# A change to a kernel

A Trainium2 kernel in Tile for eight cores. Each change is traced through the code before it is run; then its result is given, and at the end why.

## The inputs

From the reference program:

~~~python
D_MODEL = 1024
BATCH = 1
SEQ = 1024
DEPTH = 2
N_A = DEPTH // 2
N_B = DEPTH - N_A
N_HEADS = 16
HEAD_DIM = D_MODEL // N_HEADS
CONV_W = 31
FFN_DIM = 2816
FFN_CONV_W = 3
PLE_DIM = 256
Q_BLOCK = 128
LN_EPS = 1e-5
DN_ALPHA = (2.0 * DEPTH) ** 0.25
DN_BETA = (8.0 * DEPTH) ** -0.25
kernel_name = "yoco_conformer_stickbreaking_hybrid"
_drawn_inputs = setup_float32
def setup_float32(seed: int = 0) -> dict:
    key = jax.random.key(0)
    ks = jax.random.split(key, 32)
    D, F = D_MODEL, FFN_DIM
    def nrm(k, shape, scale):
        return jax.random.normal(k, shape, jnp.float32) * scale
    return {
        "x": nrm(ks[0], (BATCH, SEQ, D), 1.0),
        "p": nrm(ks[1], (DEPTH, BATCH, SEQ, PLE_DIM), 1.0),
        "a_pw1_w": nrm(ks[2], (N_A, D, 2 * D), D ** -0.5),
        "a_pw1_b": nrm(ks[3], (N_A, 2 * D), 0.02),
        "a_dw_w": nrm(ks[4], (N_A, CONV_W, D), CONV_W ** -0.5),
        "a_dw_b": nrm(ks[5], (N_A, D), 0.02),
        "a_ln_g": 1.0 + nrm(ks[6], (N_A, D), 0.02),
        "a_ln_b": nrm(ks[7], (N_A, D), 0.02),
        "a_pw2_w": nrm(ks[8], (N_A, D, D), D ** -0.5 * DN_BETA),
        "a_pw2_b": nrm(ks[9], (N_A, D), 0.02),
        "b_wq": nrm(ks[10], (N_B, D, D), D ** -0.5),
        "kv_wk": nrm(ks[11], (D, D), D ** -0.5),
        "kv_wv": nrm(ks[12], (D, D), D ** -0.5 * DN_BETA),
        "b_wo": nrm(ks[13], (N_B, D, D), D ** -0.5 * DN_BETA),
        "ln_mix_g": 1.0 + nrm(ks[14], (DEPTH, D), 0.02),
        "ln_mix_b": nrm(ks[15], (DEPTH, D), 0.02),
        "ffn_w_up": nrm(ks[16], (DEPTH, D, F), D ** -0.5),
        "ffn_w_gate": nrm(ks[17], (DEPTH, D, F), D ** -0.5),
        "ffn_conv_w": nrm(ks[18], (DEPTH, FFN_CONV_W, F), FFN_CONV_W ** -0.5),
        "ffn_conv_b": nrm(ks[19], (DEPTH, F), 0.02),
        "ffn_w_down": nrm(ks[20], (DEPTH, F, D), F ** -0.5 * DN_BETA),
        "ple_w_gate": nrm(ks[21], (DEPTH, D, D), D ** -0.5),
        "ple_w_proj": nrm(ks[22], (DEPTH, PLE_DIM, D), PLE_DIM ** -0.5 * DN_BETA),
        "ln_ffn_g": 1.0 + nrm(ks[23], (DEPTH, D), 0.02),
        "ln_ffn_b": nrm(ks[24], (DEPTH, D), 0.02),
    }
def setup_float32(seed=0):
    import zlib
    import numpy as np
    out = dict(_drawn_inputs(seed))
    spreads = {}
    factors = {'a_pw1_b': 8.0,
     'a_dw_b': 6.757,
     'a_ln_g': 62.629,
     'a_ln_b': 66.828,
     'a_pw2_b': 23.549,
     'ffn_conv_b': 8.0}
    for name, (base, spread) in spreads.items():
        noise = np.random.default_rng([zlib.crc32(name.encode()), seed]).standard_normal(out[name].shape)
        drawn = base * np.exp(spread * noise) if base else spread * noise
        out[name] = __import__('jax').numpy.asarray(drawn.astype(out[name].dtype))
    for name, factor in factors.items():
        out[name] = (out[name] * factor).astype(out[name].dtype)
    return out
def setup_inputs():
    return {k: jnp.asarray(v).astype(jnp.bfloat16) for k, v in setup_float32(0).items()}
~~~

## The kernel

This version passes the check below. Parts that the changes do not touch are left out, as marked.

~~~python
import numpy as np
import ml_dtypes
import concourse.bass as bass
from concourse import mybir
BF = mybir.dt.bfloat16
F32 = mybir.dt.float32
F16 = mybir.dt.float16
ACTF = mybir.ActivationFunctionType
OP = mybir.AluOpType
ALPHA = float((2.0 * 2) ** 0.25)
EPS = 1e-5
MASKV = -60000.0
# ... lines 13 to 29 left out
def _constants():
    i = np.arange(128)
    ident = np.eye(128)
# ... lines 33 to 43 left out
def kernel(tc, ins, outs):
    nc = tc.nc
    G8 = [list(range(8))]
# ... lines 47 to 50 left out
    pid_sp = nc.sync.partition_id()
    pid_pl = nc.gpsimd.partition_id()
# ... lines 53 to 59 left out
    ):
        def big(name):
            return PS.tile([128, 2, 512], F32, name=name, tag="big", bufs=3)
        def sm(name):
            return PS.tile([128, 512], F32, name=name, tag="sm", bufs=2)
# ... lines 65 to 67 left out
        def sync_dep(ins, on):
            tc.add_manual_dep(
                ins.ins, on.ins.name, mybir.DependencyInfo(mybir.DependencyClass.Sync, mybir.DependencyReason.DATA)
            )
        bulk = []
        def load(out_ap, in_ap, after=None):
            d = nc.sync.dma_start(out=out_ap, in_=in_ap)
            if after is not None:
                sync_dep(d, after)
            if len(bulk) >= 3:
                sync_dep(d, bulk[-3])
            bulk.append(d)
        def load_xtok(h, q):
# ... lines 81 to 84 left out
            o = h * 512 + q * 256
            nc.sync.dma_start(out=t[:], in_=ins["x"][0, o:o + 256, :].rearrange("(a p) d -> p a d", p=128))
            return t
        x_tok = {}
# ... lines 89 to 98 stand in the diff
        x_tok[0, 1] = load_xtok(0, 1)
        for s in (1, 0):
            nc.sync.dma_start(out=pw1[:, :, s, :], in_=pw1src[:, :, s, bass.ds(pid_sp * 128, 128)])
        x_tok[1, 0] = load_xtok(1, 0)
        x_tok[1, 1] = load_xtok(1, 1)
        ident = cb[:, 0, :]
# ... lines 105 to 109 left out
        meanf = cf[:, 128:256]
        neghalf = cf[:, 256:320]
        epsf = cf[:, 320:322]
        onesf = cf[:, 322:450]
# ... lines 114 to 130 stand in the diff
            psb = ps[:].bitcast(BF)
            nc.tensor.transpose(psb[:, 0:128], rows[:], ident)
            nc.vector.tensor_copy(vT[:, c0:c0 + n], psb[:, 0:n])
        vtrans(vrow, 0, 34)
# ... lines 135 to 145 left out
        PT = 24
        diag = U2.tile([128, PT, 128], BF, name="diag", offset=8192)
        for k in range(PT):
            nc.vector.tensor_scalar(diag[:, k, :], ident, vT[:, k:k + 1], None, OP.mult)
        HGO = 8192 + PT * 256
# ... lines 151 to 167 stand in the diff
            t = P.tile([128, 3, 512], BF, name=f"hsend{h}")
            nc.gpsimd.memset(t[96:128, 2, :], 0.0)
            hsend.append(t)
        vrow2 = P.tile([128, 128], BF, name="vrow2")
        nc.vector.memset(vrow2[:], 0.0)
        nc.gpsimd.dma_start(out=vrow2[24:32, :], in_=ins["a_ln_g"][0].rearrange("(k p) -> k p", p=128))
        nc.gpsimd.dma_start(out=vrow2[32:40, :], in_=ins["a_ln_b"][0].rearrange("(k p) -> k p", p=128))
        for m in range(3):
            r0 = m * 6
            nc.gpsimd.dma_start(
                out=vrow2[r0:r0 + 6, 0:MW[m]],
                in_=ins["ffn_conv_w"].rearrange("l k f -> (l k) f")[:, m * 128:m * 128 + MW[m]],
            )
            r1 = 18 + m * 2
            nc.gpsimd.dma_start(out=vrow2[r1:r1 + 2, 0:MW[m]], in_=ins["ffn_conv_b"][:, m * 128:m * 128 + MW[m]])
        def load_sq(name, src, tag, after=None):
            t = P.tile([128, 8, D], BF, name=name, tag=tag)
            v = src.rearrange("(k p) n -> p k n", p=128)
# ... lines 186 to 213 stand in the diff
        def load_ug(l, after=None):
            t = P.tile([128, 8, 2, FS], BF, name=f"wug{l}", tag="wug")
            for i, nm in enumerate(("ffn_w_gate", "ffn_w_up")):
                v = ins[nm][l].rearrange("(k p) f -> p k f", p=128)
# ... lines 218 to 228 stand in the diff
                t = U.tile([128, 3, D], BF, name=f"wd{l}_{R}", offset=R * 6144)
                base = R * FS
                load(
                    t[:, 0:2, :], ins["ffn_w_down"][l, base:base + 256, :].rearrange("(m p) n -> p m n", p=128),
                    after if R == rs[0] else None,
                )
# ... lines 235 to 247 stand in the diff
            t = P.tile([128, 512], F32, name=f"r0{h}", tag="r", bufs=2)
            nc.gpsimd.tensor_scalar(t[:], xres[h][:], ALPHA, None, OP.mult)
            nc.gpsimd.tensor_tensor(t[:], t[:], pw2b[:], OP.add)
            r0.append(t)
        convps = {}
        def conv_dve(h):
            acc = U2.tile([128, 512], F32, name=f"acc{h}", tag="acc", bufs=2, offset=0)
            for k in range(PT, TAPS):
                o = 512 * h + k + 2
                if k == PT:
                    nc.vector.tensor_scalar(acc[:], hg[:, o:o + 512], vT[:, k:k + 1], dwb, OP.mult, OP.add)
                else:
                    nc.vector.scalar_tensor_tensor(
# ... lines 261 to 276 stand in the diff
            for k in range(8):
                i = nc.tensor.matmul(pm[:, 0:64], meanw, src[:, k, :], start=(k == 0), stop=(k == 7))
                ev = ev or i
            for k in range(8):
# ... lines 281 to 286 stand in the diff
            nc.vector.tensor_copy(mu[:], pm[:, 0:64])
            pv = P.tile([64, 2], F32, name=f"cpv{h}", tag="cpv")
            nc.vector.tensor_copy(pv[:], pm[0:64, 64:66])
            v = P.tile([64, 1], F32, name=f"cvv{h}", tag="cvv")
            nc.vector.scalar_tensor_tensor(v[:], pv[:, 0:1], pv[:, 0:1], pv[:, 1:2], op0=OP.mult, op1=OP.subtract)
            vi = nc.vector.tensor_scalar(v[:], v[:], -1.0, EPS, OP.mult, OP.add)
            rs = P.tile([64, 1], F32, name=f"crs{h}", tag="crs")
            nc.gpsimd.tensor_tensor(rs[:], v[:], neghalf[0:64, 0:1], OP.pow)
            dg = P.tile([64, 64], F32, name=f"cdg{h}", tag="cdg")
# ... lines 296 to 302 stand in the diff
            for q in range(2):
                nc.vector.tensor_tensor(
                    xr[:, q * 4:q * 4 + 4], xc[:, q * 4:q * 4 + 4],
                    pm[:, 128:192].unsqueeze(1).to_broadcast([128, 4, 64]), OP.mult,
# ... lines 307 to 320 stand in the diff
            mv = P.tile([128, 2], F32, name=f"mv{nm}", tag="mv", bufs=2)
            nc.vector.bn_aggr(mv[:], st[:])
            yield
            pp = sm(f"pp{nm}")
            nc.tensor.matmul(pp[:, 0:2], onesf, epsf, start=True, stop=False)
            nc.tensor.matmul(pp[:, 0:2], pairf, mv[:], start=False, stop=True)
            pv = P.tile([128, 2], F32, name=f"pv{nm}", tag="pv", bufs=2)
            nc.vector.tensor_copy(pv[:], pp[:, 0:2])
            dm = P.tile([128, 1], F32, name=f"dm{nm}", tag="dm", bufs=2)
            nc.vector.tensor_tensor(dm[:], mv[:, 0:1], pv[:, 0:1], OP.subtract)
            v = P.tile([128, 1], F32, name=f"v{nm}", tag="v", bufs=2)
            vi = nc.vector.scalar_tensor_tensor(v[:], dm[:], dm[:], pv[:, 1:2], op0=OP.mult, op1=OP.add)
            rs = P.tile([128, 1], F32, name=f"rs{nm}", tag="rs", bufs=2)
            nc.gpsimd.tensor_tensor(rs[:], v[:], neghalf[:, 0:1], OP.pow)
            yg = P.tile([128, 512], F32, name=f"yg{nm}", tag="yg", bufs=2)
            with tc.issue_after(vi.ins):
                nc.vector.scalar_tensor_tensor(yg[:], y[:], pv[:, 0:1], bc[gname][:, l, :], op0=OP.subtract, op1=OP.mult)
            xo = P.tile([128, 512], BF, name=f"xo{nm}", tag="xo", bufs=4)
            for q in range(2):
                nc.vector.scalar_tensor_tensor(
                    xo[:, q * 256:q * 256 + 256], yg[:, q * 256:q * 256 + 256], rs[:],
                    bc[bname][:, l, q * 256:q * 256 + 256], op0=OP.mult, op1=OP.add,
                )
            xos[nm] = xo
            yield
        xos = {}
        def to_T(nm, xo, h):
            ps = sm(f"tr{nm}")
            psb = ps[:].bitcast(BF)[:, 0:512].rearrange("p (f a t) -> p f a t", f=4, a=2)
            for f in range(4):
                nc.tensor.transpose(psb[:, f].rearrange("p a t -> p (a t)"), xo[:, f * 128:(f + 1) * 128], ident)
            xt = P.tile([128, 8, 64], BF, name=f"xt{nm}", tag=f"xt{h}", bufs=2)
            dst = xt[:].rearrange("p (a f) t -> p f a t", a=2)
            nc.vector.tensor_copy(dst, psb)
            return xt
        def allgather(cc, sem, dst, src):
            inc = cc.remote_dma_broadcast_einops(dst[:], src[:], remote_sem=sem, repeat="R p k t -> S p k (R t)")
            cc.wait_inc(sem, inc, acquire=[dst[:]])
        def a2a(cc, sem, dst, src):
            inc = cc.remote_dma_broadcast_einops(
                dst[:], src[:], remote_sem=sem, rearrange="R p (S t) -> S p R t", sizes={"t": 64}
            )
            cc.wait_inc(sem, inc, acquire=[dst[:]])
# ... lines 364 to 375 stand in the diff
            nc.vector.tensor_scalar(t0[0:M], Gt[0:M, m, c0 - 2:c0 + 510], cw(l, 0, m), cbias(l, m), OP.mult, OP.add)
            t1 = U2.tile([128, 512], BF, name=f"t1_{l}{h}{m}", tag="t1", bufs=2, offset=6400 + 2048)
            nc.vector.scalar_tensor_tensor(
                t1[0:M], Gt[0:M, m, c0 - 1:c0 + 511], cw(l, 1, m), t0[0:M], op0=OP.mult, op1=OP.add
            )
            t2 = U2.tile([128, 512], BF, name=f"t2_{l}{h}{m}", tag="t2", bufs=2, offset=6400 + 4096)
            nc.vector.scalar_tensor_tensor(
                t2[0:M], Gt[0:M, m, c0:c0 + 512], cw(l, 2, m), t1[0:M], op0=OP.mult, op1=OP.add
            )
# ... lines 385 to 391 stand in the diff
            return Gt
        def a2a_h(cc, sem, HT, h):
            inc = cc.remote_dma_broadcast_einops(
                HT[:].rearrange("p r m t -> p (r m) t"), hsend[h][:], remote_sem=sem,
                rearrange="R p m (S t) -> S p (R m) t", sizes={"t": 64},
            )
            cc.wait_inc(sem, inc, acquire=[HT[:]])
        pT = P.tile([128, 2, 2, 128], BF, name="pT")
        def make_pT():
            for l in range(2):
                ps = sm(f"pT{l}")
                psb = ps[:].bitcast(BF)[:, 0:256].rearrange("p (k t) -> p k t", k=2)
                for k in range(2):
                    nc.tensor.transpose(psb[:, k, :], ptok[:, l, k * 128:(k + 1) * 128], ident)
                nc.vector.tensor_copy(pT[:, l], psb)
        def ple_r(l, h, xt, xo, plg, plp):
# ... lines 408 to 430 stand in the diff
                        nc.tensor.matmul(
# ... lines 432 to 493 stand in the diff
            wo = load_sq("wo", ins["b_wo"][0], "wsq")
        HT = [P.tile([128, 8, 3, 64], BF, name=f"HT0{h}", tag=f"HT{h}") for h in range(2)]
# ... lines 496 to 523 stand in the diff
                t = U.tile(shape, dt, name=name, offset=uo[0])
                uo[0] += (n + 63) // 64 * 64
                return t
            QT = ut([128, 1024], BF, "QT")
            KT = ut([128, 1024], BF, "KT")
# ... lines 529 to 533 left out
            WB0 = WB + 8 * 2048
            def qk(h):
                ps = big(f"qk{h}")
# ... lines 537 to 547 stand in the diff
                    for k in range(8):
                        nc.tensor.matmul(
# ... lines 550 to 569 stand in the diff
                S = [None]
                def z_step(J):
                    c0 = max(0, 128 * J - 512 * h)
                    z = big(f"z{h}{J}")
                    for e in range(2):
                        nc.tensor.matmul(
                            z[:, e, c0:512], KT[e * 64:e * 64 + 64, J * 128:(J + 1) * 128],
                            QT[e * 64:e * 64 + 64, 512 * h + c0:512 * h + 512], start=True, stop=False,
                            skip_group_check=True,
                        )
                    if 128 * J >= 512 * h:
                        for e in range(2):
                            nc.tensor.matmul(z[:, e, c0:c0 + 128], ident, maskt, start=False, stop=False, skip_group_check=True)
# ... lines 583 to 585 left out
                def n_step(J):
                    c0 = max(0, 128 * J - 512 * h)
# ... lines 588 to 590 left out
                    z, sp = zs[J], sps[J]
                    Sp = S[0]
                    for e in range(2):
                        nc.tensor.matmul(z[:, e, c0:512], negl, sp[:, e, c0:512], start=False, stop=Sp is None, skip_group_check=True)
                    if Sp is not None:
                        for e in range(2):
                            nc.tensor.matmul(z[:, e, cs:512], negone, Sp[:, e, cs:512], start=False, stop=True, skip_group_check=True)
                    if J > 0:
                        Sn = U.tile([128, 2, 512], BF, name=f"S{h}{J}", tag="S", bufs=2, offset=SB)
                        if Sp is None:
                            nc.vector.tensor_copy(Sn[:, :, c0:512], sp[:, :, c0:512])
                        else:
                            if diagb:
# ... lines 604 to 618 stand in the diff
                        z_step(J - 2)
                    late()
                    yield
            at = {}
            def attn_av(h):
                nj = 4 * (h + 1)
                av = sm(f"av{h}")
# ... lines 626 to 632 stand in the diff
                            start=(J == 0), stop=(J == nj - 1), skip_group_check=True,
                        )
                    yield
# ... lines 636 to 691 stand in the diff
            s = cc.sems
            def finish(h):
                inc = cc.remote_dma_broadcast_einops(OUT[h][:], xo[h][:], remote_sem=s[2 + h], repeat="R p f -> S p R f")
                cc.wait_inc(s[2 + h], inc, acquire=[OUT[h][:]])
                for nh in range(2):
                    nc.sync.dma_start(
# ... lines 698 to 722 stand in the diff
~~~

## The check

Each version is built for the chip and then run in the instruction-level simulator with its race detector on. The run must end, and the outputs must be finite and agree with the reference within bounds. A version can fail by a data race, a semaphore race, a deadlock, NaN or inf, wrong values, a read of memory that it has not written, or a refusal by the build. The simulator fills memory that was never written with NaN and refuses most reads of bytes that still belong to an earlier tile. Tile gives a tile its slot at its first write; tiles of one tag take their slots in the order in which the code first writes them, while other ready work may be reordered; a deadlock over slots is found when the kernel is built.

## Change 1, to the kernel above

~~~diff
--- before.py
+++ after.py
@@ -89,10 +89,10 @@
         x_tok[0, 0] = load_xtok(0, 0)
         vrow = P.tile([128, 128], BF, name="vrow")
         nc.vector.memset(vrow[:], 0.0)
-        nc.sync.dma_start(out=vrow[0:31, :], in_=ins["a_dw_w"][0])
-        nc.sync.dma_start(out=vrow[31:32, :], in_=ins["a_dw_b"][:, :])
-        nc.sync.dma_start(
-            out=vrow[32:34, :], in_=ins["a_pw1_b"][0].rearrange("(s n) -> s n", s=2)[:, bass.ds(pid_sp * 128, 128)]
+        nc.scalar.dma_start(out=vrow[0:31, :], in_=ins["a_dw_w"][0])
+        nc.scalar.dma_start(out=vrow[31:32, :], in_=ins["a_dw_b"][:, :])
+        nc.gpsimd.dma_start(
+            out=vrow[32:34, :], in_=ins["a_pw1_b"][0].rearrange("(s n) -> s n", s=2)[:, bass.ds(pid_pl * 128, 128)]
         )
         pw1 = U.tile([128, 8, 2, 128], BF, name="pw1", offset=36864)
         pw1src = ins["a_pw1_w"][0].rearrange("(k p) (s n) -> p k s n", p=128, s=2)
@@ -114,17 +114,23 @@
         x0T = []
         def load_xT(h):
             xT = P.tile([128, 8, 512], BF, name=f"x0T{h}", tag=f"XA{h}")
+            last = []
             for q in range(2):
                 ps = big(f"xtr{h}{q}")
-                psb = ps[:].bitcast(BF).rearrange("p a b -> p (a b)").rearrange("p (a k t) -> p k a t", a=2, k=8)
-                for a in range(2):
-                    for k in range(8):
-                        nc.tensor.transpose(psb[:, k, a, :], x_tok[h, q][:, a, k * 128:(k + 1) * 128], ident)
-                dst = xT[:, :, q * 256:(q + 1) * 256].rearrange("p k (a t) -> p k a t", a=2)
-                nc.vector.tensor_copy(dst[:, :, 0, :], psb[:, :, 0, :])
-                nc.scalar.copy(dst[:, :, 1, :], psb[:, :, 1, :])
+                psb = ps[:].bitcast(BF).rearrange("p b n -> p (b n)").rearrange("p (g k a t) -> p g k a t", g=2, k=4, a=2)
+                dst = xT[:, :, q * 256:(q + 1) * 256].rearrange("p (g k) (a t) -> p g k a t", g=2, a=2)
+                for g in range(2):
+                    for k in range(4):
+                        kk = g * 4 + k
+                        for a in range(2):
+                            nc.tensor.transpose(psb[:, g, k, a, :], x_tok[h, q][:, a, kk * 128:(kk + 1) * 128], ident)
+                    if g == 0:
+                        last.append(nc.vector.tensor_copy(dst[:, g], psb[:, g]))
+                    else:
+                        nc.scalar.copy(dst[:, g], psb[:, g])
             x0T.append(xT)
-        load_xT(0)
+            return last[-1]
+        ev_x0 = load_xT(0)
         vT = P.tile([128, 80], F32, name="vT")
         def vtrans(rows, c0, n):
             ps = sm(f"vps{c0}")
@@ -151,17 +157,26 @@
         hg = U2.tile([128, 32 + 1024], BF, name="hg", offset=HGO)
         nc.vector.memset(hg[:, 0:32], 0.0)
         SGO = HGO + 2112
+        def run(gen, n=None):
+            while n is None or n > 0:
+                if next(gen, done) is done:
+                    return
+                if n is not None:
+                    n -= 1
+        done = object()
         def glu(h):
             ps = big(f"glu{h}")
             for s in (1, 0):
                 for k in range(8):
                     nc.tensor.matmul(ps[:, s, :], pw1[:, k, s, :], x0T[h][:, k, :], start=(k == 0), stop=(k == 7))
+                    if k == 3 or (s == 1 and k == 7):
+                        yield
             sg = U2.tile([128, 512], BF, name=f"sg{h}", tag="sg", offset=SGO)
             nc.scalar.activation(sg[:], ps[:, 1, :], ACTF.Sigmoid, bias=bg)
             nc.vector.scalar_tensor_tensor(
                 hg[:, 32 + 512 * h:32 + 512 * h + 512], ps[:, 0, :], ba, sg[:], op0=OP.add, op1=OP.mult
             )
-        glu(0)
+        run(glu(0))
         load_xT(1)
         hsend = []
         for h in range(2):
@@ -186,28 +201,31 @@
             for q in range(4):
                 load(t[:, 2 * q:2 * q + 2, :], v[:, 2 * q:2 * q + 2, :], after if q == 0 else None)
             return t
-        pw2 = load_sq("pw2", ins["a_pw2_w"][0], "wsq")
         nc.sync.dma_start(out=cb[:, 1:5, :].rearrange("p a b -> p (a b)"), in_=cb_d[:, 128:640])
         nc.sync.dma_start(out=cf[:], in_=cf_d[:, :])
+        pw2 = load_sq("pw2", ins["a_pw2_w"][0], "wsq")
+        plg = load_sq("plg0", ins["ple_w_gate"][0], "plg")
         pw2b = U.tile([128, 512], BF, name="pw2b", offset=30720)
         for nh in range(2):
-            nc.sync.dma_start(
+            d = nc.gpsimd.dma_start(
                 out=pw2b[nh * 64:nh * 64 + 64, :], in_=ins["a_pw2_b"][0, nh * 512:nh * 512 + 512].partition_broadcast(64)
             )
+            if nh == 0:
+                sync_dep(d, ev_x0)
         xres = []
         for h in range(2):
             t = U.tile([128, 512], BF, name=f"xres{h}", offset=31744 + 1024 * h)
             for nh in range(2):
-                nc.sync.dma_start(
+                nc.gpsimd.dma_start(
                     out=t[nh * 64:nh * 64 + 64, :],
-                    in_=ins["x"][0, bass.ds(pid_sp * 64 + h * 512, 64), nh * 512:nh * 512 + 512],
+                    in_=ins["x"][0, bass.ds(pid_pl * 64 + h * 512, 64), nh * 512:nh * 512 + 512],
                 )
             xres.append(t)
         bc = {}
-        def load_bc(nm):
+        def load_bc(nm, eng=None):
             t = P.tile([128, 2, 512], BF, name=f"bc_{nm}")
             for nh in range(2):
-                nc.sync.dma_start(
+                (eng or nc.sync).dma_start(
                     out=t[nh * 64:nh * 64 + 64], in_=ins[nm][:, nh * 512:nh * 512 + 512].partition_broadcast(64)
                 )
             bc[nm] = t
@@ -218,11 +236,10 @@
                 for q in range(2):
                     load(t[:, 4 * q:4 * q + 4, i, :], v[:, 4 * q:4 * q + 4, :], after if i + q == 0 else None)
             return t
-        def load_ple(l, after=None):
-            g = load_sq(f"plg{l}", ins["ple_w_gate"][l], "plg", after)
+        def load_plp(l):
             pj = P.tile([128, 2, D], BF, name=f"plp{l}", tag="plp")
             load(pj[:], ins["ple_w_proj"][l].rearrange("(k p) n -> p k n", p=128))
-            return g, pj
+            return pj
         def load_wd(l, rs, after=None):
             ts = []
             for R in rs:
@@ -235,13 +252,13 @@
                 load(t[0:96, 2, :], ins["ffn_w_down"][l, base + 256:base + FS, :])
                 ts.append(t)
             return ts
-        load_bc("ln_mix_g")
-        load_bc("ln_mix_b")
+        load_bc("ln_mix_g", nc.gpsimd)
+        load_bc("ln_mix_b", nc.gpsimd)
         ptok = U.tile([128, 2, 256], BF, name="ptok", offset=33792)
         for h in range(2):
-            nc.sync.dma_start(
+            nc.gpsimd.dma_start(
                 out=ptok[h * 64:h * 64 + 64],
-                in_=ins["p"][:, 0, bass.ds(pid_sp * 64 + h * 512, 64), :].rearrange("l t f -> t l f"),
+                in_=ins["p"][:, 0, bass.ds(pid_pl * 64 + h * 512, 64), :].rearrange("l t f -> t l f"),
             )
         r0 = []
         for h in range(2):
@@ -261,16 +278,17 @@
                         acc[:], hg[:, o:o + 512], vT[:, k:k + 1], acc[:], op0=OP.mult, op1=OP.add
                     )
             return acc
-        def conv_pe(h, k0, k1):
-            if k0 == 0:
-                convps[h] = sm(f"dw{h}")
-            for k in range(k0, k1):
+        def conv_pe(h):
+            convps[h] = sm(f"dw{h}")
+            for k in range(PT):
                 o = 512 * h + k + 2
                 nc.tensor.matmul(convps[h][:], diag[:, k, :], hg[:, o:o + 512], start=(k == 0), stop=(k == PT - 1))
+                yield
         def conv_fin(h, acc):
             hc = P.tile([128, 512], BF, name=f"hc{h}", tag=f"asend{h}")
             nc.vector.tensor_tensor(hc[:], acc[:], convps[h][:], OP.add)
             return hc
+        evs, sls = {}, {}
         def cln_stats(h, src):
             pm = sm(f"cm{h}")
             ev = None
@@ -281,6 +299,8 @@
                 nc.tensor.matmul(pm[0:64, 64:65], src[:, k, :], meanw[:, 0:1], start=(k == 0), stop=(k == 7), skip_group_check=True)
             sq = U.tile([128, 8, 64], F32, name=f"csq{h}", tag="csq", offset=46080)
             nc.scalar.activation(sq[:], src[:], ACTF.Square)
+            evs["cln", h] = ev
+            yield
             for k in range(8):
                 nc.tensor.matmul(pm[0:64, 65:66], sq[:, k, :], meanf[:, 0:1], start=(k == 0), stop=(k == 7), skip_group_check=True)
             mu = P.tile([128, 64], F32, name=f"cmu{h}", tag="cmu")
@@ -296,7 +316,7 @@
             nc.vector.tensor_scalar(dg[:], ident[0:64, 0:64], rs[:], None, OP.mult)
             xc = U.tile([128, 8, 64], BF, name=f"cxc{h}", tag="cxc", bufs=2, offset=40960)
             nc.vector.tensor_tensor(xc[:], src[:], mu[:].unsqueeze(1).to_broadcast([128, 8, 64]), OP.subtract)
-            yield ev
+            yield
             nc.tensor.matmul(pm[:, 128:192], onesf[0:64, :], dg[:], start=True, stop=True, skip_group_check=True)
             xr = U.tile([128, 8, 64], BF, name=f"cxr{h}", tag="cxr", bufs=1, offset=43008)
             sl = U.tile([128, 8, 64], BF, name=f"csl{h}", tag="csl", bufs=2, offset=44032)
@@ -307,14 +327,16 @@
                 )
             for k in range(8):
                 nc.scalar.activation(sl[:, k, :], xr[:, k, :], ACTF.Silu, scale=lngT[:, k:k + 1], bias=lnbT[:, k:k + 1])
-            yield sl
-        def tok_mm(ps, lhs, rhs, nk, start=True, stop=True):
+            sls[h] = sl
+            yield
+        def tok_mm(ps, lhs, rhs, nk):
             for k in range(nk):
                 for nh in range(2):
                     nc.tensor.matmul(
                         ps[nh * 64:nh * 64 + 64, :], lhs(k), rhs(k)[:, nh * 512:nh * 512 + 512],
-                        start=(start and k == 0), stop=(stop and k == nk - 1), skip_group_check=True,
+                        start=(k == 0), stop=(k == nk - 1), skip_group_check=True,
                     )
+                yield
         def tok_ln(nm, l, y, gname, bname):
             st = P.tile([128, 6], F32, name=f"st{nm}", tag="st", bufs=2)
             nc.vector.bn_stats(st[:], y[:])
@@ -364,12 +386,14 @@
         def ffn_m(l, h, m, XT, wug, Gt):
             M = MW[m]
             ps = big(f"ug{l}{h}{m}")
-            ev = None
             for s in range(2):
                 for k in range(8):
-                    ev = nc.tensor.matmul(
+                    i = nc.tensor.matmul(
                         ps[0:M, s, :], wug[:, k, s, m * 128:m * 128 + M], XT[:, k, :], start=(k == 0), stop=(k == 7)
                     )
+                    evs["col", l, h, m] = i
+                    if k == 3 or (k == 7 and s == 0):
+                        yield
             c0 = 2 + 512 * h
             nc.scalar.copy(Gt[0:M, m, c0:c0 + 512], ps[0:M, 0, :])
             t0 = U2.tile([128, 512], BF, name=f"t0_{l}{h}{m}", tag="t0", bufs=2, offset=6400)
@@ -385,7 +409,10 @@
             s_ = U2.tile([128, 512], BF, name=f"s_{l}{h}{m}", tag="s_", bufs=2, offset=6400 + 6144)
             nc.scalar.activation(s_[0:M], t2[0:M], ACTF.Silu)
             nc.vector.tensor_tensor(hsend[h][0:M, m, :], s_[0:M], ps[0:M, 1, :], OP.mult)
-            return ev
+            yield
+        def col(l, h, XT, wug, Gt):
+            for m in range(3):
+                yield from ffn_m(l, h, m, XT, wug, Gt)
         def make_G(l):
             Gt = U2.tile([128, 3, 1028], BF, name=f"G{l}", offset=0)
             nc.vector.memset(Gt[:, :, 0:2], 0.0)
@@ -408,23 +435,18 @@
             xa = P.tile([128, 512], F32, name=f"xa{l}{h}", tag="xa", bufs=2)
             nc.gpsimd.tensor_scalar(xa[:], xo[:], ALPHA, None, OP.mult)
             ps = big(f"ple{l}{h}")
-            tok_mm(ps[:, 1, :], lambda k: pT[:, l, k, h * 64:h * 64 + 64], lambda k: plp[:, k, :], 2)
-            tok_mm(ps[:, 0, :], lambda k: xt[:, k, :], lambda k: plg[:, k, :], 3, stop=False)
-            yield
-            tok_mm(ps[:, 0, :], lambda k: xt[:, k + 3, :], lambda k: plg[:, k + 3, :], 5, start=False)
+            yield from tok_mm(ps[:, 1, :], lambda k: pT[:, l, k, h * 64:h * 64 + 64], lambda k: plp[:, k, :], 2)
+            yield from tok_mm(ps[:, 0, :], lambda k: xt[:, k, :], lambda k: plg[:, k, :], 8)
             th = P.tile([128, 512], F32, name=f"th{l}{h}", tag="th")
             nc.scalar.activation(th[:], ps[:, 0, :], ACTF.Tanh, scale=0.5)
             nc.vector.scalar_tensor_tensor(th[:], th[:], 1.0, ps[:, 1, :], op0=OP.add, op1=OP.mult)
             rr = P.tile([128, 512], F32, name=f"r{l}{h}", tag="r", bufs=2)
             nc.vector.scalar_tensor_tensor(rr[:], th[:], 0.5, xa[:], op0=OP.mult, op1=OP.add)
             r[h] = rr
-            yield
         dnps = {}
-        def down_mm(l, h, HT, wd, R0, R1):
-            if R0 == 0:
-                dnps[h] = big(f"dn{l}{h}")
-            ps = dnps[h]
-            for R in range(R0, R1):
+        def down(l, h, HT, wd):
+            ps = big(f"dn{l}{h}")
+            for R in range(8):
                 for m in range(3):
                     M = MW[m]
                     for nh in range(2):
@@ -432,62 +454,86 @@
                             ps[nh * 64:nh * 64 + 64, 0, :], HT[0:M, R, m, :], wd[R][0:M, m, nh * 512:nh * 512 + 512],
                             start=(R == 0 and m == 0), stop=(R == 7 and m == 2), skip_group_check=True,
                         )
-        def add_res(nm, r, ps):
-            y = P.tile([128, 512], F32, name=f"y{nm}", tag="y", bufs=2)
-            nc.vector.tensor_tensor(y[:], r[:], ps[:, 0, :], OP.add)
-            return y
-        def mix_out(l, h, lhs, w, resid):
-            ps = big(f"mx{l}{h}")
-            tok_mm(ps[:, 0, :], lhs, lambda k: w[:, k, :], 8)
-            return add_res(f"m{l}{h}", resid, ps)
+                yield
+            nm = "bd"[l] + str(h)
+            add_res(nm, r[h], ps[:, 0, :], h)
+            ln[h] = tok_ln(nm, l, y[h], "ln_ffn_g", "ln_ffn_b")
+            next(ln[h])
+        def add_res(nm, r, ps, h):
+            t = P.tile([128, 512], F32, name=f"y{nm}", tag="y", bufs=2)
+            nc.vector.tensor_tensor(t[:], r[:], ps, OP.add)
+            y[h] = t
+        def mix(l, h, lhs, w, resid):
+            ps = big(f"mx{l}{h}")[:, 0, :] if l == 0 else sm(f"mx{l}{h}")[:]
+            yield from tok_mm(ps, lhs, lambda k: w[:, k, :], 8)
+            nm = "ac"[l] + str(h)
+            add_res(nm, resid[:], ps, h)
+            ln[h] = tok_ln(nm, l, y[h], "ln_mix_g", "ln_mix_b")
+            next(ln[h])
+        def fin_ln(nm, h):
+            next(ln[h])
+            xo[h] = xos[nm]
+        def gather(nm, h, sem, dst):
+            xT[h] = to_T(nm, xo[h], h)
+            allgather(cc, sem, dst, xT[h])
         xT, xo, r, ln, y = {}, {}, {}, {}, {}
         C1 = [P.tile([128, 8, 64], BF, name=f"C1{h}", tag=f"C{h}") for h in range(2)]
         X1 = [P.tile([128, 8, 512], BF, name=f"X1{h}", tag=f"XB{h}") for h in range(2)]
         with tc.collective(replica_groups=G8, shared_outs=[t[:] for t in C1 + X1], sems=4) as cc:
             s = cc.sems
             acc = conv_dve(0)
-            conv_pe(0, 0, PT)
+            run(conv_pe(0))
             hc = conv_fin(0, acc)
             a2a(cc, s[0], C1[0], hc)
-            glu(1)
-            vtrans(vrow2, 34, 40)
-            acc = conv_dve(1)
-            conv_pe(1, 0, 6)
+            g = glu(1)
+            run(g, 3)
             gc = cln_stats(0, C1[0])
-            ev = next(gc)
-            plg, plp = load_ple(0, after=ev)
-            conv_pe(1, 6, 18)
-            sl0 = next(gc)
-            conv_pe(1, 18, PT)
-            hc = conv_fin(1, acc)
-            a2a(cc, s[1], C1[1], hc)
-            y[0] = mix_out(0, 0, lambda k: sl0[:, k, :], pw2, r0[0])
-            ln[0] = tok_ln("a0", 0, y[0], "ln_mix_g", "ln_mix_b")
-            next(ln[0])
-            make_pT()
-            gc = cln_stats(1, C1[1])
-            ev = next(gc)
-            wug = load_ug(0, after=ev)
+            next(gc)
+            plp = load_plp(0)
+            wug = load_ug(0, after=evs["cln", 0])
             load_bc("ln_ffn_g")
             load_bc("ln_ffn_b")
-            next(ln[0])
-            xo[0] = xos["a0"]
-            sl1 = next(gc)
-            xT[0] = to_T("a0", xo[0], 0)
-            allgather(cc, s[2], X1[0], xT[0])
-            y[1] = mix_out(0, 1, lambda k: sl1[:, k, :], pw2, r0[1])
-            ln[1] = tok_ln("a1", 0, y[1], "ln_mix_g", "ln_mix_b")
-            next(ln[1])
-            gp = ple_r(0, 0, xT[0], xo[0], plg, plp)
-            next(gp)
-            next(ln[1])
-            xo[1] = xos["a1"]
-            next(gp)
+            run(g)
+            next(gc)
+            vtrans(vrow2, 34, 40)
+            g = conv_pe(1)
+            next(g)
+            acc = conv_dve(1)
+            run(g, 1)
+            next(gc)
+            gm = mix(0, 0, lambda k: sls[0][:, k, :], pw2, r0[0])
+            for _ in range(8):
+                run(g, 1)
+                run(gm, 1)
+            run(gm)
+            run(g, 5)
+            fin_ln("a0", 0)
+            run(g)
+            hc = conv_fin(1, acc)
+            make_pT()
+            gather("a0", 0, s[2], X1[0])
+            a2a(cc, s[1], C1[1], hc)
+            run(ple_r(0, 0, xT[0], xo[0], plg, plp))
             Gt = make_G(0)
-            ev = ffn_m(0, 0, 0, X1[0], wug, Gt)
-            xT[1] = to_T("a1", xo[1], 1)
-            allgather(cc, s[3], X1[1], xT[1])
-            wd = load_wd(0, range(8), after=ev)
+            g = col(0, 0, X1[0], wug, Gt)
+            run(g, 1)
+            gc = cln_stats(1, C1[1])
+            next(gc)
+            run(g, 1)
+            next(gc)
+            run(g, 2)
+            next(gc)
+            gm = mix(0, 1, lambda k: sls[1][:, k, :], pw2, r0[1])
+            run(gm, 1)
+            for _ in range(3):
+                run(g, 1)
+                run(gm, 3)
+            run(gm)
+            run(g, 2)
+            fin_ln("a1", 1)
+            run(g, 2)
+            gather("a1", 1, s[3], X1[1])
+            wd = load_wd(0, range(8), after=evs["cln", 1])
             wqkv = P.tile([128, 8, 3, 128], BF, name="wqkv")
             for i, src in enumerate((ins["b_wq"][0], ins["kv_wk"], ins["kv_wv"])):
                 load(wqkv[:, :, i, :], src.rearrange("(k p) n -> p k n", p=128))
@@ -496,28 +542,19 @@
         X2 = [P.tile([128, 8, 512], BF, name=f"X2{h}", tag=f"XA{h}") for h in range(2)]
         with tc.collective(replica_groups=G8, shared_outs=[t[:] for t in HT + X2], sems=4) as cc:
             s = cc.sems
-            ffn_m(0, 0, 1, X1[0], wug, Gt)
-            ffn_m(0, 0, 2, X1[0], wug, Gt)
+            run(g)
             a2a_h(cc, s[0], HT[0], 0)
-            for m in range(3):
-                ffn_m(0, 1, m, X1[1], wug, Gt)
+            run(col(0, 1, X1[1], wug, Gt))
             a2a_h(cc, s[1], HT[1], 1)
-            down_mm(0, 0, HT[0], wd, 0, 8)
-            y[0] = add_res("b0", r[0], dnps[0])
-            ln[0] = tok_ln("b0", 0, y[0], "ln_ffn_g", "ln_ffn_b")
-            next(ln[0])
-            gp = ple_r(0, 1, xT[1], xo[1], plg, plp)
-            next(gp)
-            next(ln[0])
-            xo[0] = xos["b0"]
-            next(gp)
-            down_mm(0, 1, HT[1], wd, 0, 2)
-            xT[0] = to_T("b0", xo[0], 0)
-            allgather(cc, s[2], X2[0], xT[0])
-            down_mm(0, 1, HT[1], wd, 2, 8)
-            y[1] = add_res("b1", r[1], dnps[1])
-            ln[1] = tok_ln("b1", 0, y[1], "ln_ffn_g", "ln_ffn_b")
-            next(ln[1])
+            run(down(0, 0, HT[0], wd))
+            g = ple_r(0, 1, xT[1], xo[1], plg, plp)
+            run(g, 6)
+            fin_ln("b0", 0)
+            run(g)
+            g = down(0, 1, HT[1], wd)
+            run(g, 2)
+            gather("b0", 0, s[2], X2[0])
+            run(g)
             uo = [0]
             def ut(shape, dt, name):
                 n = int(np.prod(shape[1:])) * mybir.dt.size(dt)
@@ -537,11 +574,12 @@
                 for i in range(2):
                     for k in range(8):
                         nc.tensor.matmul(ps[:, i, :], wqkv[:, k, i, :], X2[h][:, k, :], start=(k == 0), stop=(k == 7))
-                    if i == 0:
-                        nc.vector.tensor_scalar(QT[:, 512 * h:512 * h + 512], ps[:, 0, :], 0.125, None, OP.mult)
-                    else:
-                        nc.vector.tensor_copy(KT[:, 512 * h:512 * h + 512], ps[:, 1, :])
-                    yield
+                        if k % 4 == 3 and (i, k) != (1, 7):
+                            if k == 7:
+                                nc.vector.tensor_scalar(QT[:, 512 * h:512 * h + 512], ps[:, 0, :], 0.125, None, OP.mult)
+                            yield
+                nc.vector.tensor_copy(KT[:, 512 * h:512 * h + 512], ps[:, 1, :])
+                yield
             def vv(h):
                 ps = sm(f"v{h}")
                 for j in range(4):
@@ -550,20 +588,10 @@
                             ps[:, j * 128:(j + 1) * 128], X2[h][:, k, j * 128:(j + 1) * 128], wqkv[:, k, 2, :],
                             start=(k == 0), stop=(k == 7),
                         )
+                    if j < 3:
+                        yield
                 nc.vector.tensor_copy(V[:, 4 * h:4 * h + 4, :].rearrange("p a b -> p (a b)"), ps[:])
-            g0 = qk(0)
-            next(g0)
-            next(ln[1])
-            xo[1] = xos["b1"]
-            next(g0)
-            vv(0)
-            xT[1] = to_T("b1", xo[1], 1)
-            allgather(cc, s[3], X2[1], xT[1])
-        C2 = [P.tile([128, 8, 64], BF, name=f"C2{h}", tag=f"C{h}") for h in range(2)]
-        X3 = [P.tile([128, 8, 512], BF, name=f"X3{h}", tag=f"XB{h}") for h in range(2)]
-        Ws = {}
-        with tc.collective(replica_groups=G8, shared_outs=[t[:] for t in C2 + X3], sems=4) as cc:
-            s = cc.sems
+            Ws = {}
             def attn_sp(h):
                 nj = 4 * (h + 1)
                 zs, sps = {}, {}
@@ -604,15 +632,19 @@
                                 nc.vector.tensor_copy(Sn[:, :, c0:cs], sp[:, :, c0:cs])
                             nc.vector.tensor_tensor(Sn[:, :, cs:512], Sp[:, :, cs:512], sp[:, :, cs:512], OP.add)
                         S[0] = Sn
+                    if J < 2:
+                        Ws[h, J] = z[:, :, c0:512]
+                        return lambda: None
                     if h == 0:
                         W = U.tile([128, 2, N], F16, name=f"W{h}{J}", offset=WB0 + 512 * (3 - J) * (4 - J) // 2)
                     else:
                         W = U.tile([128, 2, N], F16, name=f"W{h}{J}", offset=WB + J * 2048)
                     nc.vector.tensor_copy(W[:, 0, :], z[:, 0, c0:512])
-                    Ws[h, J] = W
+                    Ws[h, J] = W[:]
                     return lambda: nc.scalar.copy(W[:, 1, :], z[:, 1, c0:512])
                 z_step(nj - 1)
                 z_step(nj - 2)
+                yield
                 for J in range(nj - 1, -1, -1):
                     late = n_step(J)
                     if J >= 2:
@@ -626,7 +658,7 @@
                 for J in range(nj):
                     c0 = max(0, 128 * J - 512 * h)
                     a = U.tile([128, 2, 512], BF, name=f"a{h}{J}", tag="a", bufs=3, offset=AB)
-                    nc.scalar.activation(a[:, :, c0:512], Ws[h, J][:], ACTF.Exp)
+                    nc.scalar.activation(a[:, :, c0:512], Ws[h, J], ACTF.Exp)
                     for e in range(2):
                         nc.tensor.matmul(
                             av[e * 64:e * 64 + 64, c0:512], V[:, J, e * 64:e * 64 + 64], a[:, e, c0:512],
@@ -636,56 +668,74 @@
                 o = P.tile([128, 512], BF, name=f"at{h}", tag=f"asend{h}")
                 nc.vector.tensor_copy(o[:], av[:])
                 at[h] = o
-            def drain(g, n=None):
-                i = 0
-                for _ in g:
-                    i += 1
-                    if i == n:
-                        break
             def mix1(h):
                 xa = P.tile([128, 512], F32, name=f"xm{h}", tag="xa", bufs=2)
                 nc.gpsimd.tensor_scalar(xa[:], xo[h][:], ALPHA, None, OP.mult)
-                y[h] = mix_out(1, h, lambda k: C2[h][:, k, :], wo, xa)
-                ln[h] = tok_ln(f"c{h}", 1, y[h], "ln_mix_g", "ln_mix_b")
-                next(ln[h])
-            drain(attn_sp(0))
-            g1 = qk(1)
-            next(g1)
-            next(g1)
-            drain(attn_av(0))
+                return mix(1, h, lambda k: C2[h][:, k, :], wo, xa)
+            g = qk(0)
+            run(g, 2)
+            fin_ln("b1", 1)
+            run(g)
+            gs = attn_sp(0)
+            gv = vv(0)
+            next(gs)
+            run(gv, 1)
+            gather("b1", 1, s[3], X2[1])
+        C2 = [P.tile([128, 8, 64], BF, name=f"C2{h}", tag=f"C{h}") for h in range(2)]
+        X3 = [P.tile([128, 8, 512], BF, name=f"X3{h}", tag=f"XB{h}") for h in range(2)]
+        with tc.collective(replica_groups=G8, shared_outs=[t[:] for t in C2 + X3], sems=4) as cc:
+            s = cc.sems
+            run(gv, 1)
+            next(gs)
+            run(gv, 1)
+            next(gs)
+            run(gv)
+            run(gs)
+            g = qk(1)
+            run(g, 2)
+            ga = attn_av(0)
+            run(ga, 2)
+            run(g, 1)
+            run(ga)
             a2a(cc, s[0], C2[0], at[0])
-            vv(1)
-            ev = nc.vector.tensor_copy(P.tile([128, 1], F32, name="mark")[:], QT[:, 1023:1024])
-            wug = load_ug(1, after=ev)
-            plg, plp = load_ple(1)
+            run(g)
+            wug = load_ug(1)
+            plg = load_sq("plg1", ins["ple_w_gate"][1], "plg")
+            plp = load_plp(1)
             gs = attn_sp(1)
-            drain(gs, 2)
-            mix1(0)
-            drain(gs, 1)
-            next(ln[0])
-            xo[0] = xos["c0"]
-            drain(gs, 2)
-            xT[0] = to_T("c0", xo[0], 0)
-            allgather(cc, s[2], X3[0], xT[0])
-            drain(gs)
+            gv = vv(1)
+            next(gs)
+            for _ in range(4):
+                run(gv, 1)
+                next(gs)
+            gm = mix1(0)
+            run(gm, 4)
+            next(gs)
+            run(gm)
+            next(gs)
+            fin_ln("c0", 0)
+            run(gs)
+            gather("c0", 0, s[2], X3[0])
             ga = attn_av(1)
-            drain(ga, 3)
             gp = ple_r(1, 0, xT[0], xo[0], plg, plp)
-            next(gp)
-            drain(ga, 2)
-            next(gp)
-            drain(ga)
+            for _ in range(4):
+                run(ga, 1)
+                run(gp, 3)
+            Gt = make_G(1)
+            g = col(1, 0, X3[0], wug, Gt)
+            run(ga)
             a2a(cc, s[1], C2[1], at[1])
             wd = load_wd(1, range(8))
-            Gt = make_G(1)
-            ffn_m(1, 0, 0, X3[0], wug, Gt)
-            mix1(1)
-            ffn_m(1, 0, 1, X3[0], wug, Gt)
-            next(ln[1])
-            xo[1] = xos["c1"]
-            ffn_m(1, 0, 2, X3[0], wug, Gt)
-            xT[1] = to_T("c1", xo[1], 1)
-            allgather(cc, s[3], X3[1], xT[1])
+            run(g, 3)
+            gm = mix1(1)
+            for _ in range(4):
+                run(gm, 2)
+                run(g, 1)
+            run(gm)
+            run(g, 1)
+            fin_ln("c1", 1)
+            run(g, 2)
+            gather("c1", 1, s[3], X3[1])
         HT = [P.tile([128, 8, 3, 64], BF, name=f"HT1{h}", tag=f"HT{h}") for h in range(2)]
         OUT = [P.tile([128, 8, 512], BF, name=f"OUT{h}", tag=f"XA{h}") for h in range(2)]
         with tc.collective(replica_groups=G8, shared_outs=[t[:] for t in HT + OUT], sems=4) as cc:
@@ -698,25 +748,16 @@
                         out=out[0, h * 512:(h + 1) * 512, nh * 512:(nh + 1) * 512].rearrange("(r t) f -> t r f", t=64),
                         in_=OUT[h][nh * 64:nh * 64 + 64],
                     )
+            run(g)
             a2a_h(cc, s[0], HT[0], 0)
-            gp = ple_r(1, 1, xT[1], xo[1], plg, plp)
-            next(gp)
-            next(gp)
-            for m in range(3):
-                ffn_m(1, 1, m, X3[1], wug, Gt)
+            run(ple_r(1, 1, xT[1], xo[1], plg, plp))
+            run(col(1, 1, X3[1], wug, Gt))
             a2a_h(cc, s[1], HT[1], 1)
-            down_mm(1, 0, HT[0], wd, 0, 8)
-            y[0] = add_res("d0", r[0], dnps[0])
-            ln[0] = tok_ln("d0", 1, y[0], "ln_ffn_g", "ln_ffn_b")
-            next(ln[0])
-            down_mm(1, 1, HT[1], wd, 0, 2)
-            next(ln[0])
-            xo[0] = xos["d0"]
+            run(down(1, 0, HT[0], wd))
+            g = down(1, 1, HT[1], wd)
+            run(g, 2)
+            fin_ln("d0", 0)
             finish(0)
-            down_mm(1, 1, HT[1], wd, 2, 8)
-            y[1] = add_res("d1", r[1], dnps[1])
-            ln[1] = tok_ln("d1", 1, y[1], "ln_ffn_g", "ln_ffn_b")
-            next(ln[1])
-            next(ln[1])
-            xo[1] = xos["d1"]
+            run(g)
+            fin_ln("d1", 1)
             finish(1)
~~~

### Trace

1. The diff in order.
 - vrow: DMAs move to scalar and gpsimd, with `pid_pl`.
 - `load_xT`: the PSUM view becomes g,k,a,t, one bank per g, and the call returns `last[-1]`.
 - `run`/`done` appear, and `glu` becomes a generator.
 - cb/cf loads move ahead of pw2; plg0 is loaded early; pw2b, xres, bc_ln_mix and ptok move to gpsimd.
 - `load_plp` replaces `load_ple`.
 - `conv_pe`, `cln_stats`, `tok_mm`, `ffn_m`, `down`, `mix`, `qk` and `vv` gain yields (tags sm, big); `evs`, `sls`, `fin_ln` and `gather` are new.
 - The four collective blocks are reordered.
 - `n_step` keeps `z` in PSUM for J<2, and `mix` for l=1 uses sm.

2. vrow. Memset on vector, then three DMAs to rows 0:31, 31:32 and 32:34. All 34 rows that `vtrans(vrow, 0, 34)` uses keep a writer. Does `pid_pl` select the right slice? It is `nc.gpsimd.partition_id()`, on the engine that issues that DMA. Each moved load (xres, ptok, bc, pw2b) keeps its destination and row formula. No cast and no transpose is involved, so either issuing engine is legal by the Trainium skill's DMA page.

3. `load_xT`. A big tile is 2x512 fp32, or 2048 bf16 per partition; g2·k4·a2·t128 = 2048. For g=1, k=3, a=1 the index is 1024+768+128, ending at 2048. The source is column block kk=7 of token half a=1; the destination is `dst[:, 1, 3, 1]`, chunk 7, tokens 128..255. Vector reads bank g=0 while TensorE fills bank g=1, and scalar reads bank 1 alone. `ev_x0` is the last vector copy; it needs only sync loads and ident, so the gpsimd DMA waiting on it closes no cycle.

4. Generators: does any tail after the last yield stay unrun? `glu(1)` yields at (1,3), (1,7), (0,3); `run(g,3)` stops at the third and `run(g)` does the sigmoid and hg write before `conv_pe(1)` reads hg. `conv_pe(1)`: 1+1+8+5 = 15 taps, then `run(g)` finishes 24 before `conv_fin`. `cln_stats` has three yields and three `next` calls for each h; `sls[h]` is set in the third, before `mix`'s lambda is called. `vtrans(vrow2, 34, 40)` precedes the third call, which is where lngT and lnbT are used. `col(0,0)`: 12 yields; 1+1+2+3+2+2 = 11, and block 2's `run(g)` writes `hsend[0]` m=2 before `a2a_h`. `col(1,0)`: 3+4+1+2 = 10, finished in block 4 before its `a2a_h`. `mix(0,1)`: 1+3+3 leaves one matmul step and the tail, taken by the third run; the further `run(gm)` gets `done` harmlessly. `ple_r(1,0)`: ten yields, up to twelve advances, complete.

5. sm, two slots, one bank each. Block 1 order: dw0, cm0, vps34, dw1, ppa0. vps34 takes dw0's slot after `conv_fin(0)`; dw1 takes vps34's after its copy, while cm0 is still live. cm0's last read (xr) precedes ppa0. Then dw1 ends in `conv_fin(1)`, and pT0, pT1, tra0 are short. cm1 ends in its third call before ppa1. Block 2: ppb1 ends, v0 opens, trb1 uses the other slot. Block 3: v0 ends before av0; v1 is complete after four advances plus the tail? `vv` yields three times, so the fourth `run(gv,1)` runs the copy. mx10, ppc0, trc0 follow, then av1 and mx11. Never three at once.

6. big, three slots of two banks. For J<2, does holding `z` starve a later tile? h=0: z03, z02, then z01 and z00 as qk0/dn01 and z03 are released. qk(1) needs one slot: z02, freed by J=2's W copies, including `late()`. `attn_av(0)` reads J=0 and 1 at `run(ga, 2)`, so z17 and z16 find slots. h=1: at J=2 `z_step(0)` comes before `late()`; live are z12, z11, z10, exactly three, since z13's `late()` ran at J=3. Afterwards z11 and z10 stay, and ple10 takes z12's slot. `mix` for l=1 uses sm, and ug10 comes after exp has read both held tiles. No cycle.

7. Is the held `z` complete when read? At J=0 and 1 the negl and negone matmuls are issued before `Ws[h, J] = z[:, :, c0:512]`. Shapes: h=0, J=1 gives c0=128 and 384 columns, matching `a[:, :, c0:512]`. Scalar may read PSUM, per the Trainium skill's PSUM page, and nothing writes those banks until release. J≥2 still gets a W tile, both halves copied, with `late()` run before the yield.

8. Interleaved accumulation. mx00 (big) alternates with dw1 (sm), mx01 with ug tiles, av1 with ple10. A `first_mm` clears bits only in its own bank and quadrants, as the PSUM page states; each group has its own tile. Within `tok_mm`, nh=0 and 1 write partitions 0:64 and 64:128, different quadrants.

9. Other slot chains. Tag r: r00 takes r0[0]'s slot after `mix(0,0)`, and r01 follows `mix(0,1)`. Tag xa: xm0, xa10, xm1; xm0 is read by `add_res` before xm1. U/U2 overlaps: `make_G(0)` at offset 0 comes after acc and diag are read; wd0 is loaded after csl1's reader `mix(0,1)`; QT at U offset 0 comes after `down(0,1)`; wd1 after `attn_av(1)`. wug1 loses its mark dependency, but its tile still follows the col(0,1) readers by tag.

10. Collectives. Gather a0 now precedes `a2a(cc, s[1], ...)`, on every core alike; each of four semaphores is used once per block and each wait follows its own send. Peers' sends depend only on earlier work. X2[0] is read after the s[2] wait; X2[1] first in block 3. OUT reuses XA after `qk(1)` and `vv(1)`; X3 reuses XB after `col(0,1)`. No shared destination is re-declared ahead of its last reader.

11. Names: `plg` is passed to `ple_r(0,1)` before rebinding; `cc`, `C2`, `wo` exist before the closures run; `evs["cln",1]` is set before `load_wd`.

12. No fault was found. The riskiest access is exp reading PSUM `z` long after attn_sp, closed by slot retention and by `run(ga, 2)` before z17. The left-out pool and sp lines carry the remaining doubt. The forecast is a pass.

Verdict before the run: it passes the check (chance of passing: 82 in 100).

### Result

The version passed the check.

## Why change 1 passed

A near version deadlocked:

~~~text
concourse.bass_interp.DeadlockException: Deadlock detected!
Tile wd1_0_1495 (needed by I-1496, InstDMACopy from kernel.py::74) is waiting for a slot of tag 'offset=0 bytes=6144 bufs=1 align_bytes=32' of pool 'U' (bufs=1); live tiles on the bytes of that tag's free slots: KT_1037, QT_1036, V_1038.
Tile z11_1359 (needed by I-1360, InstMatmult from kernel.py::603) is waiting for a slot of tag 'big' of pool 'PS' (bufs=3); all of that tag's slots are held by mx10_1342, z12_1334, z13_1310.
If the tiles on a line above must be live at the same time, raise bufs= for their tag or give some of them another tag.
[cut]
~~~

From that version to this one:

~~~diff
--- before.py
+++ after.py
@@ -457,14 +457,14 @@
                 yield
             nm = "bd"[l] + str(h)
-            add_res(nm, r[h], ps, h)
+            add_res(nm, r[h], ps[:, 0, :], h)
             ln[h] = tok_ln(nm, l, y[h], "ln_ffn_g", "ln_ffn_b")
             next(ln[h])
         def add_res(nm, r, ps, h):
             t = P.tile([128, 512], F32, name=f"y{nm}", tag="y", bufs=2)
-            nc.vector.tensor_tensor(t[:], r[:], ps[:, 0, :], OP.add)
+            nc.vector.tensor_tensor(t[:], r[:], ps, OP.add)
             y[h] = t
         def mix(l, h, lhs, w, resid):
-            ps = big(f"mx{l}{h}")
-            yield from tok_mm(ps[:, 0, :], lhs, lambda k: w[:, k, :], 8)
+            ps = big(f"mx{l}{h}")[:, 0, :] if l == 0 else sm(f"mx{l}{h}")[:]
+            yield from tok_mm(ps, lhs, lambda k: w[:, k, :], 8)
             nm = "ac"[l] + str(h)
             add_res(nm, resid[:], ps, h)
~~~

The place where the near version broke is the `big` tag, three PSUM slots, in the second attention. `mix` for layer 1 is now suspended halfway. After four loop trips z13 and z12 are live, `run(gm, 4)` opens mx10, and the next `next(gs)` runs J=3, whose `z_step(J - 2)` needs a slot for z11. z13's last read is the scalar copy in `late()`, written after that `z_step`; mx10's read is in `add_res`, reached only by the later `run(gm)`.

With mx10 on `big`, no slot is free. The near run says so: z11_1359 waits, slots held by mx10_1342, z12_1334, z13_1310. That z13's copy stays queued behind work needing z11 is likely; the message names only the holders. The wd1_0 line is likely a consequence: QT, KT and V stay live while attention is stuck.

`sm(f"mx{l}{h}")[:]` for l=1 takes mx10 off `big`, leaving exactly three tiles, z13, z12 and z11. In `sm`, v1 has been copied out by the fourth `run(gv, 1)`, so a slot is free. The kernel before this change also put the mix on `big`, but `mix1(0)` ran through its residual add before the next score step. The rule, that a tile waits until its tag has a free slot, comes from the message and the Tile statement under the check.

The trace in hindsight. The forecast was right. Step 6 decided it: it counted the `big` slots and named "`mix` for l=1 uses sm". It tested J=2, where z12, z11 and z10 fill three slots; the near run broke one step earlier, at J=3, which the step did not walk. Step 5 supplied the other half, that v1 is finished before mx10 opens in `sm`. The recounts agree: 11 of 12 yields for `col(0,0)`, 10 for `col(1,0)`, 15 taps of 24 before the last `run(g)`. The pass settles, in the simulator, the doubt over the left-out pool and sp lines in step 12. No hardware run is given, so nothing here is shown on the chip.

To carry over. When a generator that holds a PSUM tile is suspended between steps of another loop using the same tag, count the live tiles at the very next step, including tiles whose last read stays queued behind work needing the new tile.
